# A change to a kernel

A Trainium2 kernel in raw Bass. Each change is traced through the code before it is run; then its result is given, and at the end why.

## The inputs

From the reference program:

~~~python
D_MODEL = 1024
BATCH = 1
SEQ = 256
DEPTH = 1
DEC_BATCH = 8
DEC_SEQ = 1
PAST_LEN = 2048
PAGE_SIZE = 128
D_CONV = D_MODEL
CONV_W = 3
N_RET_HEADS = 4
RET_DK = D_MODEL // N_RET_HEADS
RET_DV = 2 * RET_DK
RET_QK = N_RET_HEADS * RET_DK
RET_VDIM = N_RET_HEADS * RET_DV
RET_CHUNK = 128
ROPE_BASE = 10000.0
N_EXPERTS = 32
TOP_K = 4
D_FF = D_MODEL
SWIGLU_ALPHA = 1.702
SWIGLU_LIMIT = 7.0
EXPERT_BLOCK = 128
NORM_EPS = 1e-5
SPLIT_WIDTHS = (D_CONV, D_CONV, D_CONV, RET_QK, RET_QK, RET_VDIM, RET_VDIM, D_MODEL, D_MODEL)
N_IN_COLS = sum(SPLIT_WIDTHS)
kernel_name = "hybrid_conv_retention_moe_step"
_drawn_inputs = setup_inputs
def setup_inputs(seed: int = 0) -> dict:
    key = jax.random.key(seed)
    ks = jax.random.split(key, 20)
    f32 = jnp.float32
    nrm = lambda k, s, sc: jax.random.normal(k, s, f32) * sc
    return {
        "x_prompt": nrm(ks[0], (BATCH, SEQ, D_MODEL), 1.0),
        "x_sample": nrm(ks[1], (DEC_BATCH, DEC_SEQ, D_MODEL), 1.0),
        "state_conv": nrm(ks[2], (DEPTH, DEC_BATCH, CONV_W - 1, D_CONV), 0.5),
        "state_ret": nrm(ks[3], (DEPTH, DEC_BATCH, N_RET_HEADS, RET_DK, RET_DV), 0.1),
        "norm1": 1.0 + nrm(ks[4], (DEPTH, D_MODEL), 0.02),
        "w_in": nrm(ks[5], (DEPTH, D_MODEL, N_IN_COLS), D_MODEL ** -0.5),
        "conv_w": nrm(ks[6], (DEPTH, CONV_W, D_CONV), CONV_W ** -0.5),
        "w_a": nrm(ks[7], (DEPTH, D_CONV, D_MODEL), D_CONV ** -0.5),
        "w_b": nrm(ks[8], (DEPTH, RET_VDIM, D_MODEL), RET_VDIM ** -0.5),
        "w_o": nrm(ks[9], (DEPTH, D_MODEL, D_MODEL), D_MODEL ** -0.5),
        "norm2": 1.0 + nrm(ks[10], (DEPTH, D_MODEL), 0.02),
        "w_router": nrm(ks[11], (DEPTH, D_MODEL, N_EXPERTS), D_MODEL ** -0.5),
        "b_router": nrm(ks[12], (DEPTH, N_EXPERTS), 0.01),
        "w_e1": nrm(ks[13], (DEPTH, N_EXPERTS, D_MODEL, 2 * D_FF), D_MODEL ** -0.5),
        "b_e1": nrm(ks[14], (DEPTH, N_EXPERTS, 2 * D_FF), 0.02),
        "w_e2": nrm(ks[15], (DEPTH, N_EXPERTS, D_FF, D_MODEL), D_FF ** -0.5),
        "b_e2": nrm(ks[16], (DEPTH, N_EXPERTS, D_MODEL), 0.02),
        "norm_f": 1.0 + nrm(ks[17], (D_MODEL,), 0.02),
    }
def setup_inputs(seed=0):
    import zlib
    import numpy as np
    out = dict(_drawn_inputs(seed))
    spreads = {}
    factors = {'b_router': 2.813, 'b_e1': 5.501, 'b_e2': 6.277, 'norm_f': 2.87}
    for name, (base, spread) in spreads.items():
        noise = np.random.default_rng([zlib.crc32(name.encode()), seed]).standard_normal(out[name].shape)
        drawn = base * np.exp(spread * noise) if base else spread * noise
        out[name] = __import__('jax').numpy.asarray(drawn.astype(out[name].dtype))
    for name, factor in factors.items():
        out[name] = (out[name] * factor).astype(out[name].dtype)
    return out
~~~

## The kernel

This version passes the check below. Parts that the changes do not touch are left out, as marked.

~~~python
import concourse.bass as bass
from concourse import mybir
from contextlib import ExitStack
import numpy as np
F32 = mybir.dt.float32
BF16 = mybir.dt.bfloat16
I32 = mybir.dt.int32
ALU = mybir.AluOpType
ACT = mybir.ActivationFunctionType
AX = mybir.AxisListType
D = 1024
LP = 256
NS = 8
T = LP + NS
TT = 3
ROWS = (128, 128, NS)
KD = D // 128
H = 4
DK = D // H
DV = 2 * DK
NV = DV // 128
PAST = 2048
E = 32
TOP = 4
SLOTS = 64
PAIRS = E // 2
MAX_ROUNDS = -(-T // SLOTS)
ALPHA = 1.702
LIMIT = 7.0
EPS = 1e-5
PRIMED = 1
# ... lines 32 to 37 stand in the diff
SPLITS = ((0, 2, 0, D), (0, 0, 0, D), (1, 2, 0, D), (1, 0, 0, D),
          (0, 1, 0, D // 2), (0, 1, D // 2, D), (1, 1, 0, D // 2), (1, 1, D // 2, D))
# ... lines 40 to 50 left out
WIDE_SLOTS = RING_SLOTS + 2
# ... lines 52 to 54 left out
C_ID = 0
C_TRI = C_ID + 128
C_KDEC = C_TRI + 128
C_SLOT = C_KDEC + 2 * H
C_THR = C_SLOT + SLOTS
C_PICK = C_THR + MAX_ROUNDS
C_COS = C_PICK + E + 2
C_SIN, C_COSK, C_SINK = C_COS + T, C_COS + 2 * T, C_COS + 3 * T
C_MASK = C_COS + 4 * T
N_CONST = C_MASK + H * LP
# ... lines 65 to 112 left out
        for half in range(2):
# ... lines 114 to 120 left out
def filling_alone(r, half, n, last):
    late = slot_of(half, n) >= WIDE_SLOTS // 2
# ... lines 123 to 142 left out
def laid_out_tail(inputs):
    p = np.arange(128)
    same_row = (p[:, None] % 32 == p[None, :] % 32).astype(np.float32)
# ... lines 146 to 152 stand in the diff
def mixer_order():
    main = []
    def proj(name, work=3.6):
        main.extend([(("proj", name, j), work) for j in range(4)])
    for h in range(H):
# ... lines 158 to 168 stand in the diff
        if turned:
            main.insert(len(main) - 2, turned.pop())
# ... lines 171 to 174 left out
    now, last, n = 0.0, 0.0, 0
    values_at = {}
    for event, work in main:
# ... lines 178 to 195 left out
        if n < H * NS and n // NS in values_at and now - values_at[n // NS] > VALUES_TO_STEP \
# ... lines 197 to 200 left out
            last = now
# ... lines 202 to 204 left out
    for name in ("wa", "gb", "wb"):
        for g in range(2):
            order += [("proj", (name, g), j) for j in range(4)]
    at = {e: i for i, e in enumerate(order)}
# ... lines 209 to 215 stand in the diff
    def use(name, bank):
        count[bank] += 1
        plan[name] = (bank, count[bank])
# ... lines 219 to 241 left out
    for n, (t, g) in enumerate([(0, 0), (0, 1), (1, 0), (1, 1)]):
        use(("hT", t, g), 5 + n % 3)
    use("logits", 1)
# ... lines 245 to 253 stand in the diff
    plan, uses = bank_plan(order)
    ctx = ExitStack()
    with ctx:
        def sb(name, shape, dt=F32):
            return ctx.enter_context(nc.sbuf_tensor(name, shape, dt))
        def sem(name):
            return ctx.enter_context(nc.semaphore(name))
        ring = sb("ring", [128, RING, CH])
        hx = sb("hx", [128, TT, D])
        cst = sb("cst", [128, N_CONST])
# ... lines 264 to 266 left out
        router = sb("router", [128, KD, E])
# ... lines 268 to 272 left out
        arena = sb("arena", [128, 21700])
        def view(at, *dims):
            n = int(np.prod(dims))
            assert at + n <= 21700
            v = arena[:, at:at + n]
            if len(dims) == 2:
                v = v.rearrange("p (a b) -> p a b", a=dims[0])
            if len(dims) == 3:
                v = v.rearrange("p (a b c) -> p a b c", a=dims[0], b=dims[1])
            return v
# ... lines 283 to 289 left out
        sg = view(6592, 2, 4, T)
        qT = view(8704, 4, T)
# ... lines 292 to 307 stand in the diff
        cc = view(8704, 4, T)
        U = view(9760, 4, T + 2)
# ... lines 310 to 314 left out
        gbs = view(8704, KD, T)
        xn2 = [view(0, D), cst[:, C_COS:C_COS + D], view(1024, D)]
# ... lines 317 to 327 stand in the diff
        pick = view(2240, SLOTS).bitcast(BF16).rearrange("p (e s) -> p e s", e=2)
        xgT = view(0, KD, 128)
        gcl = view(1024, 2, 512)
        ucl = view(15072, 2, 512)
        sig = view(16096, 2, 512)
# ... lines 333 to 335 left out
        actT = view(17120, 2, 512)
        ysb = view(18144, D)
        pgT = view(21344, LP + 32)
# ... lines 339 to 355 left out
        psum = [ctx.enter_context(nc.psum_tensor(f"bank{n}", [128, 512], F32)) for n in range(8)]
        cos, sin = cst[:, C_COS:C_COS + T], cst[:, C_SIN:C_SIN + T]
        cosk, sink = cst[:, C_COSK:C_COSK + T], cst[:, C_SINK:C_SINK + T]
        ident = cst[:, C_ID:C_ID + 128]
# ... lines 360 to 363 left out
        v_kept_dram = nc.dram_tensor("v_kept", (len(DEFERRED), 128, 2, DV), F32, kind="Internal").ap()
        k_kept_dram = nc.dram_tensor("k_kept", (len(DEFERRED), 128, 2, DK), F32, kind="Internal").ap()
# ... lines 366 to 382 left out
        qk_ready = sem("qk_ready")
        vs_out = [sem("vs_out0"), sem("vs_out1")]
        gate_sig, st_out = sem("gate_sig"), sem("st_out")
# ... lines 386 to 388 left out
        vb_in = [sem(f"vb_in{n}") for n in range(2)]
        S_scaled, S_new, S_read = sem("S_scaled"), sem("S_new"), sem("S_read")
# ... lines 391 to 397 stand in the diff
        sumsq2, mean2, root2 = sem("sumsq2"), sem("mean2"), sem("root2")
        part_ready, rest_ready, parts_zero = sem("part_ready"), sem("rest_ready"), sem("parts_zero")
        h_decode, xps_ready = sem("h_decode"), sem("xps_ready")
        xn2_ready, below_max, gate_exp = sem("xn2_ready"), sem("below_max"), sem("gate_exp")
        selected, routed, rounds_ready = sem("selected"), sem("routed"), sem("rounds_ready")
# ... lines 403 to 405 left out
        pg_turned, pgT_ready = sem("pg_turned"), sem("pgT_ready")
        up_done, g_clip, u_clip, sig_ready, ug_ready, act_ready = (sem("up_done"), sem("g_clip"), sem("u_clip"),
                                                                   sem("sig_ready"), sem("ug_ready"), sem("act_ready"))
        act_turned, actT_ready, down_done = sem("act_turned"), sem("actT_ready"), sem("down_done")
        y_ready, y_hi_ready = sem("y_ready"), sem("y_hi_ready")
        combined, added, round_done = sem("combined"), sem("added"), sem("round_done")
        hs_zero, hs_ready, tail_in, pad_zero = sem("hs_zero"), sem("hs_ready"), sem("tail_in"), sem("pad_zero")
# ... lines 413 to 417 left out
        def fill(pe, name):
            bank, n = plan[name]
            if n > 1:
                pe.wait_ge(emptied[bank], n - 1)
            return psum[bank]
        def fills(ins, name):
            ins.then_inc(filled[plan[name][0]], 1)
        def read(eng, name):
            bank, n = plan[name]
            eng.wait_ge(filled[bank], n)
            return psum[bank]
        def empties(ins, name):
            ins.then_inc(emptied[plan[name][0]], 1)
        def was_read(eng, name):
            bank, n = plan[name]
            eng.wait_ge(emptied[bank], n)
        def was_filled(eng, name):
            bank, n = plan[name]
            eng.wait_ge(filled[bank], n)
# ... lines 437 to 440 left out
        def _(sp):
# ... lines 442 to 487 left out
            def load_pair(it, pair, half, first=False, alone=False, last=False):
# ... lines 489 to 502 left out
                for n in FIRST_ORDER if first else range(PAIR_CHUNKS):
                    at = slot_of(half, n)
# ... lines 505 to 515 left out
                    elif n % 2 == 0:
                        is_free(n + 1)
                        sp.dma_start(wide_slots[at // 2], src).then_inc(slot_in[at], 16)
# ... lines 519 to 527 left out
            sp.wait_ge(rounds_ready, 1)
            rounds = sp.value_load(rounds_i[0:1, 0:1], min_val=1, max_val=MAX_ROUNDS)
            with sp.If(rounds > 1):
                with sp.Fori(1, rounds) as r:
                    load_pair(r * PAIRS, 0, 0, alone=True)
                    load_rest(r)
# ... lines 534 to 541 stand in the diff
                sp.dma_start(o["y_sample"][:, 0, 256 * j:256 * (j + 1)], hs[32 * j:32 * j + NS, :]).then_inc(y_out, 16)
            sp.wait_ge(y_scaled, 1)
            sp.dma_start(o["y_prompt"][0, 0:128, :], hx[:, 0, :]).then_inc(y_out, 16)
            sp.wait_ge(y_scaled, 2)
            sp.dma_start(o["y_prompt"][0, 128:256, 0:512], hx[:, 1, 0:512]).then_inc(y_out, 16)
            sp.wait_ge(y_out, 16 * 7)
            sp.wait_ge(kept_out, 16 * len(DEFERRED))
        @block.gpsimd
        def _(pool):
            pool.memset(stat[:, :], 1.0).then_inc(const_set, 1)
            pool.memset(ones[:, :], 1.0).then_inc(const_set, 1)
# ... lines 553 to 593 left out
            pool.wait_ge(rT_ready, H)
            was_filled(pool, ("ss", H - 1))
            pool.memset(pgT[:, T:LP + 32], 0.0).then_inc(pad_zero, 1)
            pool.dma_start(b1[0:E, :], a["b_e1"][0]).then_inc(late_in, 16)
            pool.dma_start(b2[0:E, :], a["b_e2"][0]).then_inc(late_in, 16)
# ... lines 599 to 607 stand in the diff
            pool.memset(xps[:, :], 0.0).then_inc(parts_zero, 1)
            def rest(i):
# ... lines 610 to 615 left out
                else:
                    src, dst = xn2[t][0:n, lo:hi], xp[:, t, 2, lo:hi] if t < 2 else sample_part[0:n, 2, :]
                    pool.wait_ge(rest_ready, SPLITS.index((0, t, lo, hi)) + 1)
# ... lines 619 to 624 stand in the diff
            pool.wait_ge(rounds_ready, 1)
            rounds = pool.value_load(rounds_i[0:1, 0:1], min_val=1, max_val=MAX_ROUNDS)
            pool.wait_ge(routed, 1)
            with pool.Fori(0, rounds) as r:
                with pool.Fori(0, PAIRS) as pair:
                    it = r * PAIRS + pair
                    e = 2 * pair + 2
                    pool.wait_ge(P_ready, 2 * it + (2 + PRIMED))
                    pool.tensor_copy(rgc[:, :, :, :], rg[:, :, :, bass.ds(e, 2)]).then_inc(cols_ready, 1)
                    pool.wait_ge(pick_read, it + (1 + PRIMED))
                    pool.tensor_copy(pick[:, :, :],
                                     cst[:, bass.ds(e + C_PICK, 2)].rearrange("p (e o) -> p e o", o=1)
                                     .to_broadcast([128, 2, SLOTS])).then_inc(pick_ready, 1)
                pool.wait_ge(cols_ready, PAIRS * (r + 1))
# ... lines 639 to 646 left out
        def _(ac):
# ... lines 648 to 657 left out
            for event in order:
                what, *which = event
                if what == "prep":
                    n = which[0]
                    ac.wait_ge(S_in[n % 3], 16 * (n // 3 + 1))
                    ac.activation(S[n % 3], S[n % 3], ACT.Copy, scale=gamma(n // NS)).then_inc(S_scaled, 1)
                    continue
                if what == "dot":
# ... lines 666 to 668 left out
                    if n >= 2:
                        was_h, was_b = divmod(n - 2, NS)
                        if was_b == NS - 1:
# ... lines 672 to 689 stand in the diff
                            ac.wait_ge(vs_out[(h - 1) % 2], 64 * ((h - 1) // 2 + 1))
                        empties(ac.activation(vs_sb[:, :], bank[:, 0:128], ACT.Copy), event)
                elif what == "vs":
# ... lines 693 to 695 left out
                elif what == "kt":
                    bank = read(ac, event)
                    if h == H - 1:
                        ac.wait_ge(saved, 32)
                    for t in range(2):
                        ins = ac.activation(ktok[:, t, :], bank[:, DK * t:DK * (t + 1)], ACT.Copy,
                                            scale=cst[:, C_KDEC + 2 * h + t:C_KDEC + 2 * h + t + 1])
                    empties(ins, event)
                elif what == "out":
                    for g in range(2):
                        use = ("out", h, g)
                        bank = read(ac, use)
                        empties(ac.activation(rT[:, NV * h + 2 * g:NV * h + 2 * g + 2, 0:LP],
                                              bank[:, :].rearrange("p (a q) -> p a q", a=2), ACT.Copy), use)
# ... lines 710 to 725 stand in the diff
                    ac.dma_start(o["ret_prompt"][0, 0, h].rearrange("(k p) v -> p k v", p=128), st[:, :, :]).then_inc(st_out, 16)
                elif what == "sqr":
                    was_read(ac, ("rsT", h))
# ... lines 729 to 733 left out
                elif what == "ss":
# ... lines 735 to 737 left out
                    empties(ac.activation(rinv[:, :], bank[:, 0:T], ACT.Sqrt, scale=1.0 / DV, bias=stat[:, 15:16]), event)
                elif what == "ct":
# ... lines 740 to 746 stand in the diff
                            was_read(ac, ("ct", g))
                        ac.dma_start(o["conv_prompt"][0, 0], ctok[0:2, :]).then_inc(ctok_out, 16)
                        ac.dma_start(o["conv_sample"][0, :, 1, :], ctok[2:2 + NS, :]).then_inc(ctok_out, 16)
                elif what == "proj":
                    (name, g), j = which
                    if name == "g":
# ... lines 753 to 755 left out
                        ac.activation(sg[:, g % 2, j, :], bank[:, 0:T], ACT.Sigmoid).then_inc(gate_sig, 1)
# ... lines 757 to 782 left out
            use = ("wo", 2, 0)
# ... lines 784 to 799 left out
            ac.wait_ge(rest_ready, SPLITS.index((1, 2, 0, D)) + 1)
            ac.wait_ge(part_ready, SPLITS.index((1, 2, 0, D)) + 1)
            for part in range(3):
                ac.activation(xps[32 * part:32 * part + NS, :], sample_part[0:NS, part, :], ACT.Copy).then_inc(xps_ready, 1)
            ac.wait_ge(hs_zero, 1)
            for j in range(4):
                ac.activation(hs[32 * j:32 * j + NS, :], hx[0:NS, 2, 256 * j:256 * (j + 1)], ACT.Copy).then_inc(hs_ready, 1)
# ... lines 807 to 812 left out
            def low_half(g):
                ac.wait_ge(gathered, 2 * g + (1 + PRIMED))
# ... lines 815 to 850 stand in the diff
            for n, (t, c) in enumerate(ADD_TILES):
                ac.wait_ge(added, ADDS * PAIRS * rounds + (n + 2))
                ac.activation(squares3[:, n, :], hx[:, t, 512 * c:512 * (c + 1)], ACT.Square,
# ... lines 854 to 862 left out
                if n == 1:
                    ac.wait_ge(hs_summed, 1)
                    ac.activation(stat[:, 7:8], psum[3][:, 0:1], ACT.Sqrt, scale=1.0 / D, bias=stat[:, 15:16]).then_inc(hs_root, 1)
            ac.wait_ge(inv3, 2)
            ac.wait_ge(gained, 1)
            ac.activation(y_gained, y_gained, ACT.Copy, scale=stat[:, 11:12]).then_inc(y_last, 1)
# ... lines 869 to 875 stand in the diff
            for primed in (P_ready, xg_hi):
                v.sem_inc(primed, PRIMED)
            v.sem_inc(added, ADDS)
            def own(ins):
                steps[0] += 1
                ins.then_inc(dve, 1)
# ... lines 882 to 930 left out
            def rotate(event):
# ... lines 932 to 947 left out
                v.wait_ge(qk_ready, qk[0])
            qk = [0]
            for event in order:
                what, *which = event
                if what == "prep":
# ... lines 953 to 958 left out
                    v.scalar_tensor_tensor(S[n % 3][:, 1, :], vb[n % 2], ks[:, h % 2, NS + b:NS + b + 1],
                                           S[n % 3][:, 1, :], ALU.mult, ALU.add).then_inc(S_new, 1)
                elif what == "dot":
# ... lines 962 to 968 stand in the diff
                elif what == "step" and which[0] % NS == NS - 1:
                    h = which[0] // NS
                    empties(v.tensor_copy(rs_t[:, :], read(v, ("rs", h))[:, 0:128]), ("rs", h))
# ... lines 972 to 982 left out
                elif what == "ss":
# ... lines 984 to 991 left out
                        ins = v.tensor_tensor(rT[:, NV * h + j, :], rT[:, NV * h + j, :], sg[:, h % 2, j, :], ALU.mult)
# ... lines 993 to 1002 stand in the diff
                    settle()
                elif what == "sc":
# ... lines 1005 to 1008 left out
                    own(v.tensor_tensor(sc[:, 0:LP], bank[:, 0:LP], mask(h, LP), ALU.mult))
# ... lines 1010 to 1016 stand in the diff
                        was_read(v, ("proj", ("ch", g), j))
# ... lines 1018 to 1030 left out
                elif what == "proj":
                    (name, g), j = which
# ... lines 1033 to 1039 stand in the diff
                            normalize()
                        if (name, g, j) == ("q", 0, 3):
# ... lines 1042 to 1050 left out
                    elif name == "ch":
                        bank = read(v, event)
# ... lines 1053 to 1058 stand in the diff
                        empties(v.tensor_tensor(U[:, j, 2:T + 2], bank[:, 0:T], cc[:, j, :], ALU.mult), event)
                    elif name == "cb":
# ... lines 1061 to 1076 left out
            def turned(t, g):
                n = ROWS[t]
                use = ("hT", t, g)
# ... lines 1080 to 1209 left out
            rounds = v.value_load(rounds_i[0:1, 0:1], min_val=1, max_val=MAX_ROUNDS)
# ... lines 1211 to 1228 left out
            def activate(it, e):
                v.wait_ge(up_done, 2 * it + (e + 1))
                v.tensor_scalar(gcl[:, e, :], psum[2 * e][:, :], LIMIT, None, ALU.min).then_inc(g_clip, 1)
                v.tensor_scalar(ucl[:, e, :], psum[2 * e + 1][:, :], LIMIT, -LIMIT, ALU.min, ALU.max).then_inc(u_clip, 1)
                v.wait_ge(g_clip, 2 * it + e + 1)
                v.wait_ge(u_clip, 2 * it + e + 1)
                v.scalar_tensor_tensor(ucl[:, e, :], ucl[:, e, :], 1.0, gcl[:, e, :], ALU.add, ALU.mult).then_inc(ug_ready, 1)
                v.wait_ge(ug_ready, 2 * it + e + 1)
                v.wait_ge(sig_ready, 2 * it + e + 1)
                v.tensor_tensor(acts[:, e, :], ucl[:, e, :], sig[:, e, :], ALU.mult).then_inc(act_ready, 1)
            def expert_pair(r, pair, first=False):
                it = r * PAIRS + pair
                if not first:
                    add_results(it - 1)
                activate(it, 0)
                one_hots(it + 1, it + 1)
                activate(it, 1)
                high_half(it + 1)
# ... lines 1247 to 1252 stand in the diff
                with v.Fori(1, PAIRS) as pair:
                    expert_pair(r, pair)
# ... lines 1255 to 1267 left out
        def _(pe):
            at = [0]
# ... lines 1270 to 1275 left out
            first = {}
# ... lines 1277 to 1310 left out
            for event in order:
# ... lines 1312 to 1339 left out
                elif what == "kt":
                    h = which[0]
                    hh = 2 * (h % 2)
# ... lines 1343 to 1351 left out
                elif what == "sc":
                    hh = 2 * (which[0] % 2)
# ... lines 1354 to 1381 left out
                elif what == "step":
                    n = which[0]
                    h, b = divmod(n, NS)
                    use = ("rs", h)
# ... lines 1386 to 1436 left out
            def route_logits(t, ks=range(KD)):
# ... lines 1438 to 1440 left out
                for g in range(2 if t < 2 else 1):
                    if 4 * g in ks:
                        was_read(pe, ("hT", t, g))
                for k in ks:
# ... lines 1445 to 1460 stand in the diff
                for j in range(4):
# ... lines 1462 to 1472 left out
            route_logits(2)
# ... lines 1474 to 1484 stand in the diff
                for s in range(t + 1):
# ... lines 1486 to 1515 left out
            rounds = pe.value_load(rounds_at, min_val=1, max_val=MAX_ROUNDS)
# ... lines 1517 to 1541 left out
            def expert_pair(r, pair, two, half, first=False, alone=False, last=False):
                it = r * PAIRS + pair
                g = it
                two = r * (PAIRS // 2) + two
                def slot_ready(n):
                    at = slot_of(half, n)
# ... lines 1548 to 1553 left out
                def first_layer(e, ks):
                    for k in ks:
                        if e == 0 and k in (0, 4):
                            pe.wait_ge(xg_hi if k else xg_lo, g + (1 + PRIMED))
                        n = W1_CHUNKS * e + k // W1_KS
                        if k >= 0 and k % W1_KS == 0:
                            slot_ready(n)
                        for q in range(2):
                            for side in range(2):
                                out = psum[2 * e + q][64 * side:64 * (side + 1), :]
                                c = D * q + 512 * side
                                if k < 0:
                                    pe.matmul(out, pick[:, e, :], bp[:, c:c + 512], start=True, stop=False)
                                else:
                                    ins = pe.matmul(out, xgT[:, k, 64 * e:64 * (e + 1)],
                                                    held(n, 2 * D * (k % W1_KS) + c), start=False, stop=k == KD - 1)
                        if k >= 0 and k % W1_KS == W1_KS - 1:
# ... lines 1571 to 1579 stand in the diff
                    first_layer(0, range(6, KD))
                pe.wait_ge(P_ready, 2 * g + (2 + PRIMED))
                for t, n in enumerate(ROWS):
                    ins = pe.transpose(psum[TURN_BANKS[0]][:, 128 * t:128 * t + n],
# ... lines 1584 to 1590 stand in the diff
                    pe.wait_ge(act_ready, 2 * it + e + 1)
                    for k in range(4):
                        ins = pe.transpose(psum[TURN_BANKS[e]][:, 128 * k:128 * (k + 1)], acts[:, e, 128 * k:128 * (k + 1)], ident)
                    ins.then_inc(act_turned, 1)
                def second_layer(e, fs):
                    if fs[0] == 0:
# ... lines 1597 to 1601 left out
                        pe.wait_ge(actT_ready, 2 * it + (e + 1))
                    for f in fs:
# ... lines 1604 to 1612 left out
                        if f % W2_FS == W2_FS - 1:
                            ins.then_inc(down_done if f == KD - 1 else chunk_used, 1)
                first_layer(1, range(-1, 4))
# ... lines 1616 to 1624 stand in the diff
                expert_pair(r, 0, 0, 0, first=True)
                expert_pair(r, 1, 0, 1, alone=True)
# ... lines 1627 to 1631 left out
                pe.wait_ge(xg_lo, PAIRS * r + (PAIRS + 1 + PRIMED))
                pe.wait_ge(xg_hi, PAIRS * r + (PAIRS + 1 + PRIMED))
# ... lines 1634 to 1636 left out
            pe.matmul(psum[3][:, 0:1], same_row, stat[:, 4:5], start=True, stop=True).then_inc(hs_summed, 1)
# ... lines 1638 to 1657 left out
~~~

## The check

Each version is built for the chip and then run in the instruction-level simulator with its race detector on. The run must end, and the outputs must be finite and agree with the reference within bounds. A version can fail by a data race, a semaphore race, a deadlock, NaN or inf, wrong values, a read of memory that it has not written, or a refusal by the build. The simulator fills memory that was never written with NaN and refuses most reads of bytes that still belong to an earlier tile. The race detector takes semaphore waits and drains, with what follows from them, as order. Queue order serves between TensorE's matmuls and transposes, except in the row-tile case below; on another engine it does not order a compute instruction's write after an earlier compute instruction's read, whatever the distance. It also counts as data races, when nothing orders them, two engines on one PSUM bank and 32-partition quadrant, reads included; two matmuls from different row tiles of one tiling mode into one bank and quadrant; and two Pool instructions in which different Q7 cores both read or both write the same 16 partitions, the cores being counted from each operand's start partition. A wait on an engine's compute instruction covers its earlier compute instructions. Most reads of SBUF or PSUM bytes last written under another tensor's name are refused, padding included.

## Change 1, to the kernel above

~~~diff
--- before.py
+++ after.py
@@ -32,6 +32,7 @@
 ADDS = 5
 ADD_BANKS = (3, 6, 7, 4, 2)
 TURN_BANKS = (5, 3)
+LATE_BANKS = (0, 1)
 Y_BANKS = (4, 2)
 ADD_TILES = ((0, 0), (0, 1), (1, 0), (1, 1))
 TILE_ORDER = (2, 0, 1)
@@ -146,7 +147,7 @@
     return np.concatenate([same_row, np.repeat(inputs["norm_f"].reshape(4, 256), 32, axis=0)], axis=1)
 PROJ_BANKS = 3
 RS_BANK, TURN_BANK, SUM_BANK = 3, 4, 5
-DEFERRED = (2, 3)
+DEFERRED = (0, 1, 2)
 STEP_EVERY = 6.2
 VALUES_TO_STEP = 18.0
 CONV_ORDER = (("cc", 0), ("ch", 0), ("cc", 1), ("cb", 0), ("ch", 1))
@@ -158,11 +159,16 @@
         if h % 2 == 0:
             proj(("q", h // 2))
             proj(("k", h // 2))
-        main.extend([(("v", h, 2), 2.2), (("vs", h), 0.0), (("v", h, 0), 7.0), (("qs", h), 0.0), (("kt", h), 0.5),
-                     (("sc", h), 1.4), (("v", h, 1), 7.0)])
-        proj(("g", h))
-        main.append((("out", h), 2.7))
-        main.append((("save", h), 0.0) if h in DEFERRED else (("st", h), 3.6))
+        main.extend([(("v", h, 2), 2.2), (("vs", h), 0.0), (("v", h, 0), 7.0), (("qs", h), 0.0)])
+        if h == 0:
+            main.append((("kt", h), 1.0))
+        main.extend([(("sc", h), 1.4), (("v", h, 1), 7.0)])
+        if h in DEFERRED:
+            proj(("g", h))
+            main.extend([(("out", h), 2.7), (("save", h), 0.0)])
+        else:
+            main.extend([(("kt", h), 1.0), (("out", h), 2.7), (("st", h), 3.6)])
+            proj(("g", h))
     turned = []
     for n, g in CONV_ORDER + (("ga", 0), ("cb", 1)):
         proj((n, g))
@@ -209,7 +215,7 @@
     assert len(at) == len(order)
     assert at["ss", H - 2] < at["proj", ("ga", 0), 0]
     for h in range(H - 2):
-        assert at["ss", h] < at["proj", ("g", h + 2), 0] and at["rsT", h] < at["qs", h + 2]
+        assert at["ss", h] < at["proj", ("g", h + 2), 0] and (h + 3 >= H or at["rsT", h] < at["qs", h + 3])
     return order
 def bank_plan(order):
     count, plan = [0] * 8, {}
@@ -245,9 +251,11 @@
     use("last_logits", 6)
     use("rank", 2)
     use("count", 1)
-    for i, h in enumerate(DEFERRED):
-        use(("st", h, 0), (0, 3)[i])
-        use(("st", h, 1), (4, 2)[i])
+    use(("st", 0, 0), 0)
+    use(("st", 0, 1), 4)
+    use(("kt", 1), 3)
+    use(("st", 1, 0), 3)
+    use(("st", 1, 1), 2)
     return plan, count
 def build(nc, a, o):
     order = mixer_order()
@@ -292,16 +300,16 @@
         kT = view(9760, 4, T)
         rot = view(10816, 4, T)
         v_sb = view(11872, 2, DV)
-        values = [v_sb, v_sb, v_sb, view(14000, 2, DV)]
+        values = [v_sb, view(14000, 2, DV), v_sb, view(14000, 2, DV)]
         vs_sb = view(12896, 128)
         ktok = view(13024, 2, DK)
         sc = view(13536, 384)
-        st = view(14000, 2, DV)
+        st = v_sb
         sq = view(15100, NV, T)
         rinv = view(16160, T)
         rq = view(16424, 2, DV)
         one_col = view(21576, 63)
-        qv = view(21640, 2, 2 * NS)
+        qv = view(21640, 3, 2 * NS)
         ks = view(17448, 2, 2 * NS)
         S = [view(17480 + 1024 * n, 2, DV) for n in range(3)]
         vb = [view(20552 + 512 * n, DV) for n in range(2)]
@@ -317,11 +325,13 @@
         hT = view(8704, KD, T)
         ws = view(0, D)
         route = view(19168, 20, E)
-        squares2 = [view(10816, D), view(10816 + 3 * D // 2, D), view(18144, D)]
+        squares2 = [view(10816, D), view(10816 + 3 * D // 2, D), view(0, D)]
         xp = view(10816, 3 * 2 * D // 2).bitcast(BF16).rearrange("p (t n d) -> p t n d", n=3, t=2)
-        v_kept = [view(15072, 2, DV), view(16096, 2, DV)]
-        k_kept = [view(17120, 2, DK), view(17632, 2, DK)]
-        st_kept = [cst[:, C_COS + at:C_COS + at + D].rearrange("p (k v) -> p k v", k=2) for at in (D, 0)]
+        v_kept = [view(15072, 2, DV), view(17120, 2, DV), hx[:, 2, :].rearrange("p (t v) -> p t v", t=2)]
+        kT_kept = [None, [arena[:, 18144 + at:18144 + at + DK] for at in (0, DK)],
+                   [arena[:, 14784:14784 + DK], router[:, :, :].rearrange("p k e -> p (k e)")]]
+        k_kept = [view(16096, 2, DK), view(18656, 2, DK), view(19168, 2, DK)]
+        st_kept = [view(1024, 2, DV)] + [cst[:, C_COS + at:C_COS + at + D].rearrange("p (k v) -> p k v", k=2) for at in (D, 0)]
         xps = view(13888, D // 2).bitcast(BF16)
         P = view(2048, TT * 2 * SLOTS // 2).bitcast(BF16).rearrange("p (t s) -> p t s", s=SLOTS)
         Pg = view(14400, TT * 2, SLOTS)
@@ -391,7 +401,10 @@
         rq_half, rq_ready, rq_used = sem("rq_half"), sem("rq_ready"), sem("rq_used")
         sq_ready, sq_half, sq_sum = sem("sq_ready"), sem("sq_half"), sem("sq_sum")
         rT_ready, ctok_out, merged_ready = sem("rT_ready"), sem("ctok_out"), sem("merged_ready")
-        saved, kept_in, kept_read = sem("saved"), sem("kept_in"), sem("kept_read")
+        saved, kept_read = sem("saved"), sem("kept_read")
+        kept_in = [sem(f"kept_in{h}") for h in DEFERRED]
+        ktok_ready = sem("ktok_ready")
+        kT_turned, late_ktok, late_state, late_read = sem("kT_turned"), sem("late_ktok"), sem("late_state"), sem("late_read")
         kept_out = sem("kept_out")
         prepared = sem("prepared")
         late_in = sem("late_in")
@@ -534,8 +547,9 @@
             sp.wait_ge(up_done, 2 * PAIRS * rounds)
             sp.dma_start(slots[0][:, 0:384], a["tail"]).then_inc(tail_in, 16)
             sp.dma_start(nfb, a["norm_f"].rearrange("(o n) -> o n", o=1).to_broadcast([128, D])).then_inc(tail_in, 16)
-            sp.wait_ge(kept_read, 2 * len(DEFERRED))
-            for i, h in enumerate(DEFERRED):
+            sp.wait_ge(kept_read, 4)
+            sp.wait_ge(late_read, 2 * rounds)
+            for i, h in ((1, 1), (2, 2)):
                 sp.dma_start(o["ret_prompt"][0, 0, h].rearrange("(k p) v -> p k v", p=128), st_kept[i]).then_inc(kept_out, 16)
             sp.wait_ge(hs_out, 1)
             for j in range(4):
@@ -599,9 +613,12 @@
             pool.dma_start(n2b[:, :], a["norm2"][0:1, :].to_broadcast([128, D])).then_inc(late_in, 16)
             pool.wait_ge(prepared, 1)
             pool.wait_ge(saved, 32 * len(DEFERRED))
-            for i in range(len(DEFERRED)):
-                pool.dma_start(v_kept[i], v_kept_dram[i]).then_inc(kept_in, 16)
-                pool.dma_start(k_kept[i], k_kept_dram[i]).then_inc(kept_in, 16)
+            pool.dma_start(v_kept[0], v_kept_dram[0]).then_inc(kept_in[0], 16)
+            pool.dma_start(k_kept[0], k_kept_dram[0]).then_inc(kept_in[0], 16)
+            pool.dma_start(v_kept[1], v_kept_dram[1]).then_inc(kept_in[1], 16)
+            for t in range(2):
+                pool.dma_start(kT_kept[1][t], k_kept_dram[1][:, t, :]).then_inc(kept_in[1], 16)
+            pool.dma_start(kT_kept[2][0], k_kept_dram[2][:, 0, :]).then_inc(kept_in[2], 16)
             pool.wait_ge(merged_ready, KD)
             pool.tensor_copy(pick[:, :, :], cst[:, C_PICK:C_PICK + 2].rearrange("p (e o) -> p e o", o=1)
                              .to_broadcast([128, 2, SLOTS])).then_inc(pick_ready, 1)
@@ -619,6 +636,10 @@
                 pool.tensor_tensor(dst, src, is_part, ALU.subtract).then_inc(rest_ready, 1)
             for i in range(4):
                 rest(i)
+            pool.wait_ge(hs_ready, 4)
+            pool.dma_start(v_kept[2], v_kept_dram[2]).then_inc(kept_in[2], 16)
+            was_filled(pool, "last_logits")
+            pool.dma_start(kT_kept[2][1], k_kept_dram[2][:, 1, :]).then_inc(kept_in[2], 16)
             pool.wait_ge(gathered, 2 + PRIMED)
             for i in range(4, len(SPLITS)):
                 rest(i)
@@ -672,18 +693,16 @@
                             was_filled(ac, ("rs", was_h))
                         else:
                             ac.wait_ge(rq_used, (NS - 1) * was_h + was_b + 1)
-                    ac.activation(rq[:, n % 2, :], S[n % 3][:, 0, :], ACT.Copy, scale=qv[:, h % 2, b:b + 1]).then_inc(rq_half, 1)
+                    ac.activation(rq[:, n % 2, :], S[n % 3][:, 0, :], ACT.Copy, scale=qv[:, h % 3, b:b + 1]).then_inc(rq_half, 1)
                     continue
                 h = which[0]
                 if what == "v":
                     t = which[1]
                     bank = read(ac, event)
                     if t < 2:
-                        if t == 0 and h >= 1:
-                            if h == H - 1:
-                                ac.wait_ge(st_out, 16 * (H - len(DEFERRED)))
-                            else:
-                                was_filled(ac, ("st", h - 1, 1))
+                        if t == 0 and h >= 2:
+                            was_filled(ac, ("out", h - 2, 1))
+                            ac.wait_ge(saved, 32 * (h - 1))
                         empties(ac.activation(values[h][:, t, :], bank[:, :], ACT.Copy), event)
                     else:
                         if h >= 1:
@@ -710,16 +729,21 @@
                 elif what == "save":
                     for t in range(2):
                         was_read(ac, ("v", h, t))
-                    was_read(ac, ("kt", h))
-                    i = DEFERRED.index(h)
-                    ac.dma_start(v_kept_dram[i], values[h]).then_inc(saved, 16)
-                    ac.dma_start(k_kept_dram[i], ktok[:, :, :]).then_inc(saved, 16)
+                    ac.dma_start(v_kept_dram[h], values[h]).then_inc(saved, 16)
+                    if h == 0:
+                        was_read(ac, ("kt", h))
+                        ac.dma_start(k_kept_dram[h], ktok[:, :, :]).then_inc(saved, 16)
+                    else:
+                        hh = 2 * (h % 2)
+                        ac.wait_ge(qk_ready, 8 * (h // 2 + 1))
+                        ac.dma_start(k_kept_dram[h], kT[:, hh:hh + 2, 0:LP]).then_inc(saved, 16)
                 elif what == "st":
                     for g in range(2):
                         use = ("st", h, g)
                         bank = read(ac, use)
-                        if g == 0 and h >= 1:
-                            ac.wait_ge(st_out, 16 * h)
+                        if g == 0:
+                            was_filled(ac, ("out", H - 2, 1))
+                            ac.wait_ge(saved, 32 * len(DEFERRED))
                         empties(ac.activation(st[:, g, :], bank[:, :], ACT.Copy), use)
                     for g in range(2):
                         was_read(ac, ("st", h, g))
@@ -740,7 +764,7 @@
                     bank = read(ac, event)
                     if h == 0:
                         was_filled(ac, ("out", H - 1, 1))
-                        ac.wait_ge(saved, 32 * len(DEFERRED))
+                        was_filled(ac, ("st", H - 1, 1))
                     empties(ac.activation(ctok[0:NS + 2, 512 * h:512 * (h + 1)], bank[0:NS + 2, :], ACT.Copy), event)
                     if h == 1:
                         for g in range(2):
@@ -815,36 +839,58 @@
                 ac.activation(xgT[:, 0:4, :], psum[6][:, :].rearrange("p (k s) -> p k s", k=4), ACT.Copy).then_inc(xg_lo, 1)
             def state_half(i, g):
                 ac.activation(st_kept[i][:, g, :], read(ac, ("st", DEFERRED[i], g))[:, :], ACT.Copy).then_inc(kept_read, 1)
+            def ktok_half(i, t, bank):
+                return ac.activation(k_kept[i][:, t, :], bank[:, DK * t:DK * (t + 1)], ACT.Copy,
+                                     scale=cst[:, C_KDEC + 2 * i + t:C_KDEC + 2 * i + t + 1])
             ac.wait_ge(xn2_ready, 4)
             state_half(0, 0)
             state_half(0, 1)
             low_half(0)
             ac.wait_ge(below_max, 1)
             ac.activation(route[:, 3:6, :], route[:, 3:6, :], ACT.Exp).then_inc(gate_exp, 1)
+            ac.wait_ge(kept_read, 2)
+            ac.dma_start(o["ret_prompt"][0, 0, 0].rearrange("(k p) v -> p k v", p=128), st_kept[0]).then_inc(st_out, 16)
             split(1, 1, 0, D // 2)
             split(1, 1, D // 2, D)
+            bank = read(ac, ("kt", 1))
+            for t in range(2):
+                ins = ktok_half(1, t, bank)
+            empties(ins, ("kt", 1))
             ac.wait_ge(rest_ready, len(SPLITS))
             state_half(1, 0)
             state_half(1, 1)
             ac.wait_ge(rounds_ready, 1)
             rounds = ac.value_load(rounds_i[0:1, 0:1], min_val=1, max_val=MAX_ROUNDS)
+            def expert_pair(r, pair, late=False):
+                it = r * PAIRS + pair
+                ac.wait_ge(pg_turned, it + (1 + PRIMED))
+                ac.wait_ge(pad_zero, 1)
+                ac.activation(pgT[:, 0:T], psum[TURN_BANKS[0]][:, 0:T], ACT.Copy).then_inc(pgT_ready, 1)
+                for e in range(2):
+                    ac.wait_ge(g_clip, 2 * it + e + 1)
+                    ac.activation(sig[:, e, :], gcl[:, e, :], ACT.Sigmoid, scale=ALPHA).then_inc(sig_ready, 1)
+                    if late and e == 1:
+                        for g in range(2):
+                            ac.wait_ge(late_state, 2 * r + g + 1)
+                            ac.activation(st_kept[2][:, g, :], psum[LATE_BANKS[g]][:, :], ACT.Copy).then_inc(late_read, 1)
+                    if e == 0:
+                        low_half(it + 1)
+                    ac.wait_ge(act_turned, 2 * it + e + 1)
+                    ac.activation(actT[:, e, :], psum[TURN_BANKS[e]][:, :], ACT.Copy).then_inc(actT_ready, 1)
+                    if late and e == 0:
+                        ac.wait_ge(routed, 1)
+                        ac.wait_ge(kT_turned, r + 1)
+                        for t in range(2):
+                            ktok_half(2, t, psum[LATE_BANKS[1]]).then_inc(late_ktok, 1)
+                for e in range(2):
+                    ac.wait_ge(down_done, 2 * it + e + 1)
+                    ac.activation(ysb[SLOTS * e:SLOTS * (e + 1), 512:1024], psum[Y_BANKS[e]][64:128, :], ACT.Copy)\
+                        .then_inc(y_hi_ready, 1)
             with ac.Fori(0, rounds) as r:
-                with ac.Fori(0, PAIRS) as pair:
-                    it = r * PAIRS + pair
-                    ac.wait_ge(pg_turned, it + (1 + PRIMED))
-                    ac.wait_ge(pad_zero, 1)
-                    ac.activation(pgT[:, 0:T], psum[TURN_BANKS[0]][:, 0:T], ACT.Copy).then_inc(pgT_ready, 1)
-                    for e in range(2):
-                        ac.wait_ge(g_clip, 2 * it + e + 1)
-                        ac.activation(sig[:, e, :], gcl[:, e, :], ACT.Sigmoid, scale=ALPHA).then_inc(sig_ready, 1)
-                        if e == 0:
-                            low_half(it + 1)
-                        ac.wait_ge(act_turned, 2 * it + e + 1)
-                        ac.activation(actT[:, e, :], psum[TURN_BANKS[e]][:, :], ACT.Copy).then_inc(actT_ready, 1)
-                    for e in range(2):
-                        ac.wait_ge(down_done, 2 * it + e + 1)
-                        ac.activation(ysb[SLOTS * e:SLOTS * (e + 1), 512:1024], psum[Y_BANKS[e]][64:128, :], ACT.Copy)\
-                            .then_inc(y_hi_ready, 1)
+                expert_pair(r, 0)
+                expert_pair(r, 1, late=True)
+                with ac.Fori(2, PAIRS) as pair:
+                    expert_pair(r, pair)
             ac.activation(stat[:, 13:14], stat[:, 12:13], ACT.Sqrt)
             ac.wait_ge(added, ADDS * PAIRS * rounds + 1)
             ac.activation(squares3[:, 4, 0:256], hs[:, :], ACT.Square, accum_out=stat[:, 4:5]).then_inc(hs_squared, 1)
@@ -869,7 +915,6 @@
             ac.wait_ge(y_last, 1)
             ac.dma_start(o["y_prompt"][0, 128:256, 512:D], y_gained).then_inc(y_out, 16)
             ac.wait_ge(row0_out, 16)
-            ac.wait_ge(st_out, 16 * (H - len(DEFERRED)))
         @block.vector
         def _(v):
             steps = [0]
@@ -962,7 +1007,7 @@
                     n = which[0]
                     h, b = divmod(n, NS)
                     v.wait_ge(rq_half, n + 1)
-                    v.scalar_tensor_tensor(rq[:, n % 2, :], S[n % 3][:, 1, :], qv[:, h % 2, NS + b:NS + b + 1],
+                    v.scalar_tensor_tensor(rq[:, n % 2, :], S[n % 3][:, 1, :], qv[:, h % 3, NS + b:NS + b + 1],
                                            rq[:, n % 2, :], ALU.mult, ALU.add).then_inc(rq_ready, 1)
                     v.wait_ge(rq_ready, n + 1)
                     v.sem_inc(S_read, 1)
@@ -993,10 +1038,10 @@
                     ins.then_inc(rT_ready, 1)
                 elif what == "qs":
                     h = which[0]
-                    if h >= 2:
-                        was_filled(v, ("rs", h - 2))
+                    if h >= 3:
+                        was_filled(v, ("rs", h - 3))
                     for half in range(2):
-                        own(v.tensor_copy(qv[:, h % 2, NS * half:NS * (half + 1)], qT[:, 2 * (h % 2) + half, LP:T]))
+                        own(v.tensor_copy(qv[:, h % 3, NS * half:NS * (half + 1)], qT[:, 2 * (h % 2) + half, LP:T]))
                         v.tensor_copy(ks[:, h % 2, NS * half:NS * (half + 1)], kT[:, 2 * (h % 2) + half, LP:T])\
                             .then_inc(qs_ready, 1)
                     v.wait_ge(qs_ready, 2 * (h + 1))
@@ -1010,7 +1055,8 @@
                     empties(v.tensor_tensor(sc[:, LP:384], bank[:, LP:384], mask(h, 128), ALU.mult), event)
                 elif what == "taps":
                     g = which[0]
-                    v.wait_ge(saved, 32 * len(DEFERRED))
+                    was_filled(v, ("st", H - 1, 1))
+                    v.wait_ge(st_out, 16)
                     def tap(j, i):
                         return par[:, 4 * g + j, R_CONV + i:R_CONV + i + 1]
                     for j in range(4):
@@ -1033,7 +1079,8 @@
                     if name in ("q", "k"):
                         if (name, g, j) == ("q", 1, 0):
                             was_filled(v, ("sc", 1))
-                            was_filled(v, ("kt", 1))
+                        if (name, g, j) == ("k", 1, 1):
+                            v.wait_ge(saved, 64)
                         if j % 2 == 1:
                             rotate(event)
                         if (name, g, j) == ("q", 0, 1):
@@ -1053,6 +1100,7 @@
                         was_read(v, ("proj", ("cc", g), j))
                         if (g, j) == (0, 0):
                             was_filled(v, ("out", H - 1, 1))
+                            v.wait_ge(saved, 32 * len(DEFERRED))
                             own(v.memset(U[:, :, 0:2], 0.0))
                         if (g, j) == (1, 0):
                             was_filled(v, ("ct", 0))
@@ -1247,6 +1295,7 @@
                 for e in range(2):
                     v.wait_ge(down_done, 2 * it + e + 1)
                     v.tensor_copy(ysb[SLOTS * e:SLOTS * (e + 1), 0:512], psum[Y_BANKS[e]][0:64, :]).then_inc(y_ready, 1)
+            v.wait_ge(st_out, 32)
             with v.Fori(0, rounds) as r:
                 expert_pair(r, 0, first=True)
                 v.wait_ge(hs_ready, 4)
@@ -1445,16 +1494,22 @@
                     ins = pe.matmul(psum[plan[bank_of_logits(t)][0]][0:rows, E * t:E * (t + 1)], hT[:, k, 128 * t:128 * t + rows],
                                     router[:, k, :], start=k == 0, stop=k == KD - 1)
                 return ins
-            def final_states(first, last):
-                pe.wait_ge(kept_in, 32 * len(DEFERRED))
+            def final_states(i, first, last):
+                pe.wait_ge(kept_in[i], 16 * (2, 3)[i])
                 for step in range(first, last):
-                    i, g, t = step // 4, step // 2 % 2, step % 2
+                    g, t = divmod(step, 2)
                     use = ("st", DEFERRED[i], g)
                     bank = fill(pe, use) if t == 0 else psum[plan[use][0]]
                     ins = pe.matmul(bank[:, :], k_kept[i][:, t, 128 * g:128 * (g + 1)], v_kept[i][:, t, :],
                                     start=t == 0, stop=t == 1)
                     if t == 1:
                         fills(ins, use)
+            def turn_kept(i, bank):
+                for t in range(2):
+                    for half in range(2):
+                        ins = pe.transpose(bank[:, DK * t + 128 * half:DK * t + 128 * (half + 1)],
+                                           kT_kept[i][half][:, 128 * t:128 * (t + 1)], ident)
+                return ins
             bank = fill(pe, ("wo", 2, 0))
             for k in range(KD):
                 pe.wait_ge(merged_ready, k + 1)
@@ -1474,11 +1529,11 @@
             fills(route_logits(0), "logits")
             route_logits(1, range(0, 4))
             out_product(1, 1, range(4, 8))
-            final_states(0, 1)
+            final_states(0, 0, 1)
             turn(1, 1)
-            final_states(1, 2)
+            final_states(0, 1, 2)
             fills(route_logits(1, range(4, 8)), "last_logits")
-            final_states(2, 4)
+            final_states(0, 2, 4)
             pe.wait_ge(selected, 2)
             bank = fill(pe, "rank")
             for t, rows in enumerate(ROWS):
@@ -1571,9 +1626,12 @@
                             ins.then_inc(up_done if k == KD - 1 else chunk_used, 1)
                 pe.wait_ge(pick_ready, g + 1)
                 if first:
-                    first_layer(0, range(-1, KD))
+                    first_layer(0, range(-1, 4))
+                    pe.wait_ge(kept_in[1], 48)
+                    fills(turn_kept(1, fill(pe, ("kt", 1))), ("kt", 1))
+                    first_layer(0, range(4, KD))
                     pe.wait_ge(added, ADDS * it + ADDS)
-                    final_states(4, 8)
+                    final_states(1, 0, 4)
                 else:
                     first_layer(0, range(-1, 6))
                     combine(it - 1)
@@ -1584,7 +1642,7 @@
                                        Pg[0:n, 2 * t:2 * t + 2, :].rearrange("p e s -> p (e s)"), ident[0:n, 0:n])
                 ins.then_inc(pg_turned, 1)
                 if first:
-                    pe.wait_ge(kept_read, 2 * len(DEFERRED))
+                    pe.wait_ge(kept_read, 4)
                     pe.wait_ge(rest_ready, len(SPLITS))
                 pe.wait_ge(added, ADDS * it + ADDS)
                 def turn_acts(e):
@@ -1616,9 +1674,21 @@
                 gather(g + 1)
                 pe.wait_ge(pgT_ready, it + 1)
                 turn_acts(0)
+                if alone:
+                    pe.wait_ge(kept_in[2], 48)
+                    turn_kept(2, psum[LATE_BANKS[1]]).then_inc(kT_turned, 1)
                 first_layer(1, range(4, KD))
+                if alone:
+                    pe.wait_ge(late_ktok, 2 * r + 2)
+                    for g in range(2):
+                        for t in range(2):
+                            ins = pe.matmul(psum[LATE_BANKS[g]][:, :], k_kept[2][:, t, 128 * g:128 * (g + 1)],
+                                            v_kept[2][:, t, :], start=t == 0, stop=t == 1)
+                        ins.then_inc(late_state, 1)
                 second_layer(0, range(0, 4))
                 turn_acts(1)
+                if alone:
+                    pe.wait_ge(late_read, 2 * r + 2)
                 second_layer(0, range(4, KD))
                 second_layer(1, range(0, KD))
             with pe.Fori(0, rounds) as r:
~~~

### Trace

1. The hunks in diff order.
 - Constants: `LATE_BANKS = (0, 1)`; `DEFERRED` goes from (2, 3) to (0, 1, 2), so `len(DEFERRED)` goes from 2 to 3.
 - `mixer_order`: `kt` stays for heads 0 and 3; head 3 computes `st` before `g`; the `rsT` assert is relaxed to `h + 3`.
 - `bank_plan`: (st,0) on banks 0 and 4, (kt,1) on 3, (st,1) on 3 and 2.
 - Views: `values`, `st = v_sb`, `qv` with three slots, `squares2[2]`, `v_kept`, `kT_kept`, `k_kept`, `st_kept`.
 - Semaphores: `kept_in` becomes a list; `kT_turned`, `late_ktok`, `late_state`, `late_read` are new; `ktok_ready` is new and unused in the printed lines.
 - SP: waits for `kept_read` 4 and `late_read`; the output loop runs over (1,1), (2,2).
 - Pool: new reload DMAs, two of them behind `hs_ready` and `last_logits`.
 - ScalarE: saves, `st`, `ct`, `ktok_half`, its own output DMA for head 0, late work in pair 1; the final `st_out` wait goes.
 - VectorE: `qv` modulo 3, waits in `taps`, `k` and `ch`, and `st_out` 32 before the rounds.
 - TensorE: `turn_kept`, reordered `final_states`, late matmuls in pair 1.

2. Extents. `qv` is 3*16 = 48 words, 21640 to 21688, within 21700, and `one_col` ends at 21639. `router` is 8*32 = 256 words, which holds one half of 256 tokens. `kT[:, hh:hh+2, 0:LP]` is [128, 2, 256] and fits `k_kept_dram[h]`. All new operands have legal shapes.

3. `ks` keeps two slots although the guard at `qs` moved from `h - 2` to `h - 3`. Can `qs` 3 overwrite head 1's keys too early? With the works given, and a prep taken after at least 6.2 units, head 0 preps fall near 51, 59, 66, 76, 85, 92, 100 and 107. Head 1 preps fall near 115, 123, 130, 137, 144, 153, 161 and 169, and `qs` 3 stands near 182. The `ks` reads are in the preps, so head 1's `ks` reads precede `qs` 3 in the order. VectorE then waits on `rq_half`, which ScalarE produces in the dot. Whether that dot waits for `S_new` is in left-out lines. No fault is shown.

4. Partial counts of `saved`. Head 0 and head 1 saves issue four DMAs, 64 in all. VectorE waits for 64 at (k,1,1), before `rotate` overwrites `kT`. ScalarE waits only for 32 at v(2,0), after save 1 was issued. Could head 1's increments meet it? The Trainium skill's DMA page warns of exactly that sharing. With three projection banks v(2,0) reuses the bank of k(1,2), which VectorE empties after its wait for 64. TensorE fills v(2,0) only then, so all 64 have landed when ScalarE reads. At v(3,0), 64 is already certain before save 2 was issued. This closes on the bank chain. `saved` 96 before `U` and before `st` is the full total.

5. Head 3's state. `st = v_sb` is written after `was_filled(ac, ("out", H - 2, 1))` and `saved` 96, so both the matmul and the DMA have read head 2's values. Head 3's values sit at 14000. `taps` waits for `st_out` 16, the DMA out of `v_sb`. The exact extents of the convolution views are left out.

6. Reloads. `kept_in[0]` gets 32, `kept_in[1]` 48, `kept_in[2]` 16+16+16 = 48; `(2, 3)[i]` gives 32 and 48, and the late wait is 48. All are full counts. `hx[:, 2, :]` is overwritten after `hs_ready` 4, the last copy out of tile 2, and earlier ScalarE reads are covered. `router` is overwritten after `last_logits`, its last reader. `kT_kept[2][0]` is 14784 to 15040, just past `Pg`, which ends at 14784.

7. Head 0 state. `st_kept[0]` is 1024 to 2048, the bytes of `xn2[2]`. ScalarE has waited for `rest_ready` 3 and `part_ready` 3, and the state's bank fill follows the tile's transposes. `gcl` reuses these bytes; `v.wait_ge(st_out, 32)` covers 16 for head 3 and 16 for head 0. Closed.

8. Head 1. TensorE transposes into bank 3 once `kept_in[1]` is 48. ScalarE writes `k_kept[1]` (18656 to 19168) and empties (kt,1). `fill` for (st,1,0), the next use of bank 3, waits for that emptying, so the matmul sees both halves. `ysb` overwrites these bytes only after `down_done`, which is later on TensorE. In a second round this transpose would come before the `added` wait and might meet VectorE's bank 3 read. With 264*4/32 = 33 tokens per expert on average, one round of 64 slots is likely, so this stays secondary.

9. Head 2 in pair 1. TensorE turns into bank 1 after `act_ready` 2*it+1, so VectorE has read banks 0 and 1. ScalarE waits for `kT_turned` r+1, writes two halves, and `late_ktok` reaches 2. TensorE makes two increments of `late_state`, and ScalarE reads both banks after its second sigmoid, so VectorE is not held. `late_read` 2 gates TensorE before the next pair. For one round: turned 1, ktok 2, state 2, read 2. No cycle. `k_kept[2]` lies on `route`, guarded by `routed`.

10. SP's tail. `kept_read` 4 is met by `state_half(0, ·)` and `state_half(1, ·)`; `late_read` 2 by step 9. Then `for i, h in ((1, 1), (2, 2)):` issues two DMAs with `.then_inc(kept_out, 16)`, total 32. Head 0's output is issued by ScalarE with `.then_inc(st_out, 16)`, not `kept_out`. After the `y_out` wait stands the unchanged `sp.wait_ge(kept_out, 16 * len(DEFERRED))`. Is 48 reached? Before the change the loop over two deferred heads gave 32 and the wait was 16*2 = 32. Now `len(DEFERRED)` is 3 and the wait is 48, while the loop still gives 32. The hunk ends at the `y_sample` loop header, and the next hunk starts in the Pool block, so the wait is not edited. No other printed line, and no added one, increments `kept_out`. A DMA adds exactly its 16, so the semaphore stops at 32 and SP never gets past the wait.

11. Does `y_out` also fail? Four sample DMAs, two prompt DMAs on SP and one on ScalarE make 7, and 112 is met. Only the `kept_out` wait stays open.

12. Ranking. The shortage in `kept_out`, 32 against 48, is met on every schedule, at SP's last instruction. The doubts in steps 3 and 8 rest on left-out lines or on a second round. The forecast is a hang at the end of the SP program.

Verdict before the run: it deadlocks (chance of passing: 3 in 100).

### Result

The version deadlocked.

~~~text
DeadlockException: Deadlock detected!
simulate(): machine quiescent with 5 timeline(s) still parked — deadlock:
  The program has branches, so an instruction said to be still to come may never run.
  Core 0: SP is stuck at I-6060 (UnconditionalBranch, just after kernel.py:560): kept_out (Sem195) is 32 and must be >= 48. Everything found on this core that adds to it has run; SP I-730 (DMACopy, kernel.py:553) is the last in program order.
  Core 0: ACT is stuck at I-6066 (EventSemaphore, just after kernel.py:916): barrier_Pool_Activation_PE_DVE_SP_release (Sem97) is 0 and must be >= 1. PL I-6075 (EventSemaphore) would add 4, but comes 1 instruction after I-6074, where PL is stuck.
  Core 0: PE is stuck at I-6068 (EventSemaphore, just after kernel.py:1707): barrier_Pool_Activation_PE_DVE_SP_release (Sem97) is 0 and must be >= 1. PL I-6075 (EventSemaphore) would add 4, but comes 1 instruction after I-6074, where PL is stuck.
  Core 0: PL is stuck at I-6074 (EventSemaphore, just after kernel.py:666): barrier_Pool_Activation_PE_DVE_SP_gather (Sem96) is 3 and must be >= 4. SP I-6071 (Drain, just after kernel.py:560) would add 1, but comes 1 instruction after I-6060, where SP is stuck.
  Core 0: DVE is stuck at I-6070 (EventSemaphore, just after kernel.py:1314): barrier_Pool_Activation_PE_DVE_SP_release (Sem97) is 0 and must be >= 1. PL I-6075 (EventSemaphore) would add 4, but comes 1 instruction after I-6074, where PL is stuck.
~~~

## Trying a fix

Step 10 found this: SP is parked because `kept_out` is 32 and must be >= 48, its last addition being the loop's I-730; the other four engines only wait at the closing barrier. The wait must count the two DMAs issued there, since `st_out` already covers head 0.

~~~diff
--- before.py
+++ after.py
@@ -560,5 +560,5 @@
             sp.dma_start(o["y_prompt"][0, 128:256, 0:512], hx[:, 1, 0:512]).then_inc(y_out, 16)
             sp.wait_ge(y_out, 16 * 7)
-            sp.wait_ge(kept_out, 16 * len(DEFERRED))
+            sp.wait_ge(kept_out, 16 * (len(DEFERRED) - 1))
         @block.gpsimd
         def _(pool):
~~~

The wait now asks for 32, which the message shows reached, so SP goes on to the barrier that holds the others. It still is the full total of both output DMAs, and VectorE's wait for `st_out` 32 covers heads 3 and 0. The other uses of `len(DEFERRED)` stay right: three saves of 32 give 96. The remaining risk is a wrong value or a race that the deadlock hid; the run had otherwise reached its end, so that risk is small. Chance of passing: 88 in 100.

The patched version passed the check.

The run confirms that with the wait at 16 * (3 - 1) = 32 SP reaches the end, and that the deadlock hid no second fault in the tested run; the patched version was not run on a chip. The patch cures the fault: SP still waits for both of its output DMAs in full, and no overlap and no part of the change is given up.

## Why change 1 failed

The rule comes from the code and the message: a wait for at least a count passes only when the increments issued to that semaphore reach it. Before the change both sides followed `len(DEFERRED)` = 2, the loop by enumerating the list and the wait through its product, so they could not drift apart. A chip would hang as well (not run there): the Trainium skill's "DMA: Bandwidth & Descriptors" has a DMA with increment 16 add 16 in all, and its "Debugging Trainium Hangs" lists unsatisfiable semaphore waits as a cause.

The trace in hindsight. The forecast before the run was right, and step 10 decided it. Step 12 is slightly off in "at SP's last instruction": it is the last printed SP line, but the message puts SP I-6071 (Drain) after it. The patched version, one line different, settles steps 3, 4 and 5 for the tested run, and the stop itself shows the late handshakes of step 9 complete. Step 8's second-round doubt about bank 3 stands in the patched version too and stays open, since the lines that end a round are left out and the number of rounds is not printed. Steps 3, 4 and 5 leaned on left-out lines: the dot's waits, the projection bank plan and the convolution views.

To carry over. When a change alters the length of a list whose `len` sets a wait, or moves an increment to another semaphore, recount each wait concerned against the increments that its semaphore still gets.
